# A change to a kernel

A Trainium2 kernel in raw Bass. Each change is traced through the code before it is run; then its result is given, and at the end why.

## The inputs

From the reference program:

~~~python
D_MODEL = 1024
BATCH = 1
SEQ = 512
DEPTH = 2
N_MEM = 256
EPS = 1e-6
D_MIX = D_MODEL
MLA_HEADS = 8
MLA_NOPE = 64
MLA_ROPE = 32
MLA_V = 64
Q_LORA = 256
KV_LORA = 128
ROPE_THETA = 10000.0
Q_BLOCK = 128
MLA_WIDTH = MLA_HEADS * MLA_V
SG_HEADS = 8
SG_WIDTH = D_MIX - MLA_WIDTH
SG_HEAD_DIM = SG_WIDTH // SG_HEADS
CHUNK = 128
MEM_HEADS = 4
MEM_HEAD_DIM = D_MODEL // MEM_HEADS
D_FF = 2816
CONV_W = 3
IN_COLS = Q_LORA + KV_LORA + MLA_ROPE + 2 * SG_WIDTH
kernel_name = "hybrid_mla_gmlp_memory_convffn_encoder"
_drawn_inputs = setup_inputs
def setup_inputs(seed: int = 0) -> dict:
    key = jax.random.key(seed)
    ks = jax.random.split(key, 32)
    def nrm(k, shape, scale):
        return jax.random.normal(k, shape, jnp.float32) * scale
    def gain(k, shape):
        return 1.0 + 0.02 * jax.random.normal(k, shape, jnp.float32)
    L = DEPTH
    x = nrm(ks[0], (BATCH, SEQ, D_MODEL), 1.0)
    mem = nrm(ks[1], (BATCH, N_MEM, D_MODEL), 1.0)
    positions = (jnp.arange(SEQ, dtype=jnp.int32)[None, :]
                 + jax.random.randint(ks[2], (BATCH, 1), 0, 4096, dtype=jnp.int32))
    return {
        "x": x,
        "mem": mem,
        "positions": positions,
        "norm_mix_g": gain(ks[3], (L, D_MODEL)),
        "w_in": nrm(ks[4], (L, D_MODEL, IN_COLS), D_MODEL ** -0.5),
        "q_norm_g": gain(ks[5], (L, Q_LORA)),
        "w_uq": nrm(ks[6], (L, Q_LORA, MLA_HEADS * (MLA_NOPE + MLA_ROPE)), Q_LORA ** -0.5),
        "kv_norm_g": gain(ks[7], (L, KV_LORA)),
        "w_ukv": nrm(ks[8], (L, KV_LORA, MLA_HEADS * (MLA_NOPE + MLA_V)), KV_LORA ** -0.5),
        "sg_ln_g": gain(ks[9], (L, SG_WIDTH)),
        "sg_ln_b": nrm(ks[10], (L, SG_WIDTH), 0.02),
        "sg_w_s": nrm(ks[11], (L, SG_HEADS, CHUNK, CHUNK), 0.5 * CHUNK ** -0.5),
        "sg_b_s": gain(ks[12], (L, SG_HEADS, CHUNK)),
        "out_norm_mla_g": gain(ks[13], (L, MLA_WIDTH)),
        "out_norm_sg_g": gain(ks[14], (L, SG_WIDTH)),
        "w_out": nrm(ks[15], (L, D_MIX, D_MODEL), D_MIX ** -0.5),
        "norm_mem_g": gain(ks[16], (L, D_MODEL)),
        "mem_norm_g": gain(ks[17], (L, D_MODEL)),
        "w_mq": nrm(ks[18], (L, D_MODEL, D_MODEL), D_MODEL ** -0.5),
        "w_mkv": nrm(ks[19], (L, D_MODEL, 2 * D_MODEL), D_MODEL ** -0.5),
        "w_mo": nrm(ks[20], (L, D_MODEL, D_MODEL), D_MODEL ** -0.5),
        "norm_ffn_g": gain(ks[21], (L, D_MODEL)),
        "w_up": nrm(ks[22], (L, D_MODEL, 2 * D_FF), D_MODEL ** -0.5),
        "conv_w": nrm(ks[23], (L, CONV_W, 2 * D_FF), CONV_W ** -0.5),
        "conv_b": nrm(ks[24], (L, 2 * D_FF), 0.02),
        "w_down": nrm(ks[25], (L, D_FF, D_MODEL), D_FF ** -0.5),
        "final_norm_g": gain(ks[26], (D_MODEL,)),
    }
def setup_inputs(seed=0):
    import zlib
    import numpy as np
    out = dict(_drawn_inputs(seed))
    spreads = {}
    factors = {'q_norm_g': 5.062,
     'sg_ln_g': 8.0,
     'sg_ln_b': 8.0,
     'sg_b_s': 4.974,
     'out_norm_mla_g': 3.748,
     'out_norm_sg_g': 3.893,
     'norm_mem_g': 8.0,
     'mem_norm_g': 8.0,
     'norm_ffn_g': 3.752,
     'conv_b': 3.656,
     'final_norm_g': 2.814}
    for name, (base, spread) in spreads.items():
        noise = np.random.default_rng([zlib.crc32(name.encode()), seed]).standard_normal(out[name].shape)
        drawn = base * np.exp(spread * noise) if base else spread * noise
        out[name] = __import__('jax').numpy.asarray(drawn.astype(out[name].dtype))
    for name, factor in factors.items():
        out[name] = (out[name] * factor).astype(out[name].dtype)
    return out
~~~

## The kernel

This version passes the check below. Parts that the changes do not touch are left out, as marked.

~~~python
import numpy as np
from contextlib import ExitStack
import concourse.bass as bass
from concourse import mybir
F32 = mybir.dt.float32
F32R = mybir.dt.float32r
I32 = mybir.dt.int32
ALU = mybir.AluOpType
ACT = mybir.ActivationFunctionType
AXX = mybir.AxisListType.X
P = 128
DEPTH, SEQ, D, N_MEM = 2, 512, 1024, 256
KD = D // P
TT = SEQ // P
EPS = 1e-6
HEADS, NOPE, ROPE, VD = 8, 64, 32, 64
QK = NOPE + ROPE
Q_LORA, KV_LORA = 256, 128
SG, SG_HEADS, SG_HD = 512, 8, 64
# ... lines 20 to 48 left out
NORM_DIM = (D, Q_LORA, KV_LORA, HEADS * VD, D, D, D)
# ... lines 50 to 53 left out
TILE0 = tuple(sum(NORM_TILES[:m]) for m in range(N_NORMS + 1))
ADDS = tuple(n - 1 - (m == MLA) for m, n in enumerate(NORM_TILES))
ADD0 = tuple(sum(ADDS[:m]) for m in range(N_NORMS + 1))
Y_TILES = tuple(0 if m in (MIX, NQ, MEM, FFN) else n for m, n in enumerate(NORM_TILES))
Y0 = tuple(sum(Y_TILES[:m]) for m in range(N_NORMS + 1))
# ... lines 59 to 67 left out
ROUND = 1.5 * 2.0 ** 23
PI_IN = 3.1415925
STAT_STEPS = ((0, 1), (0, 2), (0, 2), (0, 3))
# ... lines 71 to 80 stand in the diff
    def __init__(self, ctx, nc, name, per_layer, start=0):
        self.sem = ctx.enter_context(nc.semaphore(name))
        self.per_layer, self.start = per_layer, start
    def at(self, layer, n, later=0):
        return layer * self.per_layer + (n + self.start + later * self.per_layer)
def encoder_program(nc, blocks_d, xT_d, memT_d, pos_d, par_d, ln_d, gains_d, out_d):
    with ExitStack() as ctx:
        def sb(name, shape, dt=F32):
            return ctx.enter_context(nc.sbuf_tensor(name, shape, dt))
        def sig(name, per_layer, start=0):
            return Signal(ctx, nc, name, per_layer, start)
# ... lines 92 to 97 left out
        arena = sb("arena", [P, 32, SEQ], F32R)
        work = sb("work", [P, 19, SEQ])
# ... lines 100 to 104 left out
        eps = mix_g[:, (DEPTH + 1) * KD + 4:]
        ones = sb("ones", [P, P])
        ident = sb("ident", [P, P])
# ... lines 108 to 114 stand in the diff
        cq_hi, cq_lo = arena[:, 24:26, :], arena[:, 26:28, :]
        ckv_hi, ckv_lo = arena[:, 28:29, :], arena[:, 29:30, :]
        km_hi = arena[:, 0:4, :].rearrange("p a (b n) -> p (a b) n", b=2)
        km_lo = arena[:, 4:8, :].rearrange("p a (b n) -> p (a b) n", b=2)
        vm_hi, vm_lo = arena[:, 8:12, :], arena[:, 12:16, :]
        mt_hi = arena[:, 16:20, :].rearrange("p a (b n) -> p (a b) n", b=2)
        mt_lo = arena[:, 20:24, :].rearrange("p a (b n) -> p (a b) n", b=2)
        qm_hi, qm_lo = arena[:, 16:24, :], arena[:, 24:32, :]
        pm_hi = (h_hi[:, 0:2, :], h_hi[:, 2:4, :])
        pm_lo = (h_lo[:, 0:2, :], h_lo[:, 2:4, :])
        hid_hi, hid_lo = arena[:, 0:12, :], arena[:, 12:24, :]
        u = work[:, 0:4, :]
        memT = work[:, 0:4, :].rearrange("p a (b n) -> p (a b) n", b=2)
        lat_kv, key = work[:, 6, :], work[64:128, 7, :]
        o_mla = work[:, 4:8, :]
        ln_gb = work[:, 6:8, :]
        acc, sq, nv, r0, rs = work[:, 8, :], work[:, 9:11, :], work[:, 11, :], work[:, 12, :], work[:, 13, :]
        nv_kv = work[:, 14, :]
        e = tuple(work[:, t, :] for t in (8, 9, 10, 18))
        em = work[:, 8:10, :].rearrange("p a (b n) -> p (a b) n", b=2)
        qf = work[:, 12:14, :]
        vt = work[:, 14:18, :]
        acc_o, sq_o = work[:, 14, :], work[:, 15:17, :]
        conv = work[:, 0:8, :]
        lin = work[:, 14:18, :]
        vsq = small[:, 0:4]
        vsum, nmean = small[:, 24:28], small[:, 28:32]
        sm_v, sm_r, sm_t = small[:, 32:36], small[:, 36:40], small[:, 40:44]
# ... lines 143 to 149 stand in the diff
        BM = (0, 1, 2, 3)
        BA, BB = (0, 1, 2, 3), (4, 5, 6, 7)
        BS, BT, BO = (6, 7, 5), (4, 5), (6, 7, 4, 5)
        B_PV = 3
# ... lines 154 to 156 left out
        used = sig("used", BLOCKS, SPLIT)
# ... lines 158 to 204 left out
        vh_done = sig("vh_done", 4)
        vl_done = sig("vl_done", 4)
        qp_mm = sig("qp_mm", HEADS)
        kst_done = sig("kst_done", HEADS // 2)
        qh_done = sig("qh_done", HEADS)
        qf_done = sig("qf_done", HEADS)
        ql_done = sig("ql_done", HEADS)
        kh_done = sig("kh_done", HEADS)
        kl_done = sig("kl_done", HEADS // 2)
# ... lines 214 to 217 left out
        exp_done = sig("exp_done", HEADS * TT)
        turned = sig("turned", HEADS * TT)
# ... lines 220 to 226 stand in the diff
        mix_mm = sig("mix_mm", SG_HEADS // 2 - 1)
        gated = sig("gated", SG_HEADS)
        sg_normed = sig("sg_normed", 4)
# ... lines 230 to 259 left out
        def q_bank(h):
            return (4, 6)[h] if h < 2 else 4
# ... lines 262 to 268 stand in the diff
        @block.sync
        def _(sp):
# ... lines 271 to 289 left out
        def _(gp):
# ... lines 291 to 301 left out
            def layer(l):
                def need(s, n):
                    gp.wait_ge(s.sem, s.at(l, n))
                def low(b, i=0, step=0):
                    gp.wait_ge(hi_done.sem, l * BLOCKS + i * step + (b + 1))
                    gp.tensor_tensor(w_lo[:, b % SPLIT, :], raw[:, b % RAW, :], w_hi[:, b % SPLIT, :].bitcast(F32),
                                     ALU.subtract).then_inc(lo_done.sem, 1)
# ... lines 309 to 314 left out
                def query_low(h):
                    need(qh_done, h + 1)
                    gp.tensor_tensor(q_lo[:, h % 2, :], qf[:, h % 2, :], q_hi[:, h % 2, :].bitcast(F32),
                                     ALU.subtract).then_inc(ql_done.sem, 1)
# ... lines 319 to 322 left out
                def gate_norm(t):
# ... lines 324 to 326 left out
                    gp.tensor_tensor(vt[:, t, :], vt[:, t, :], ln_gb[:, 1, :], ALU.add).then_inc(vn_done.sem, 1)
# ... lines 328 to 374 left out
        def _(act):
            act.sem_inc(used.sem, SPLIT)
            act.dma_start(work[64:128, 2, :].bitcast(I32), pos_d.to_broadcast([2 * ROPE, SEQ])).then_inc(const_in, 16)
            def hi(l, m, t, x_tiles, later=0):
# ... lines 379 to 381 left out
                act.activation(h_hi[:, t, :], x[:, t, :], ACT.Copy, scale=g).then_inc(nhi_done.sem, 1)
# ... lines 383 to 393 left out
            def first_hi(t):
                act.wait_ge(*((x_first, 16) if t == 0 else (x_in[t // 2], 16)))
                act.activation(h_hi[:, t, :], x[:, t, :], ACT.Copy, scale=mix_g[:, t:t + 1]).then_inc(nhi_done.sem, 1)
            def layer(l):
                def need(s, n):
                    act.wait_ge(s.sem, s.at(l, n))
                def split(b, i=0, step=0):
# ... lines 401 to 405 left out
                    act.activation(w_hi[:, b % SPLIT, :], raw[:, r, :], ACT.Copy).then_inc(hi_done.sem, 1)
                def split_first():
                    act.wait_ge(used.sem, 1)
                    act.wait_ge(half_in, 16)
                    act.activation(w_hi[:, 0, 0:512], raw[:, 0, 0:512], ACT.Copy).then_inc(half_hi, 1)
                    act.wait_ge(raw_in[0].sem, 16)
                    act.activation(w_hi[:, 0, 512:BLK], raw[:, 0, 512:BLK], ACT.Copy).then_inc(hi_done.sem, 1)
# ... lines 413 to 455 left out
                if l == 0:
                    for t in range(KD):
# ... lines 458 to 462 left out
                        if t == 5:
                            act.wait_ge(trig_dve, 1)
                            act.activation(turn_q[64:128, 0, :], work[64:128, 0, :], ACT.Sin).then_inc(trig_act, 1)
# ... lines 466 to 489 left out
                for j in range(2):
                    act.activation(cq_hi[:, j, :], ps[4 + j][:, :], ACT.Copy, scale=par[:, G_Q + j:G_Q + j + 1])\
# ... lines 492 to 496 left out
                for p in range(2):
                    act.activation(k_hi[64:128, p, :], ps[7][64:128, :], ACT.Copy).then_inc(kpe_hi.sem, 1)
# ... lines 499 to 508 left out
                for t in range(TT):
                    if t < TT - 1:
# ... lines 511 to 517 stand in the diff
                ahead(B_HEAD[0])
                def q_part(h):
                    need(qf_done, h + 1)
                    act.activation(q_hi[:, h % 2, :], qf[:, h % 2, :], ACT.Copy).then_inc(qh_done.sem, 1)
                def k_even(p):
                    block_used(B_HEAD[p])
                    act.activation(k_hi[0:64, 0, :], ps[k_bank(p)][0:64, :], ACT.Copy).then_inc(kh_done.sem, 1)
                    if p > 0:
                        need(kodd_done, p)
                    act.activation(k_odd[:, :], ps[k_bank(p)][64:128, :], ACT.Copy).then_inc(kst_done.sem, 1)
                def k_second(p):
                    need(kst_done, p + 1)
                    act.activation(k_hi[0:64, 1, :], k_odd[:, :], ACT.Copy).then_inc(kh_done.sem, 1)
# ... lines 531 to 536 left out
                def turned_hi(i):
                    need(turned, i + 1)
                    h, t = divmod(i, TT)
                    if t == 0 and h >= 2:
                        need(pv_mm, h - 1)
# ... lines 542 to 552 stand in the diff
                        need(svl_done, 4)
                    if t == 3:
                        need(add_done, ADD0[MLA] + 1)
                    act.activation(acc_o if t == 0 else sq_o[:, (t - 1) % 2, :], o_mla[:, t, :], ACT.Square)\
                        .then_inc(sq_done.sem, 1)
                def gate_turned(f):
                    need(sg_turned, f + 1)
                    act.activation(h_hi[:, 4 + f, :], ps[BT[f % 2]][:, :], ACT.Copy,
# ... lines 561 to 578 left out
                        .then_inc(vg_done.sem, 1)
                act.preload_act_table_set("natural_log_exp_and_others")
                for i in range(HEADS * TT):
# ... lines 582 to 589 stand in the diff
                    if t == 0 and h + 2 < HEADS:
                        q_part(h + 2)
                    if (h, t) in SQUARE_STEPS:
# ... lines 593 to 609 left out
                    if (h, t) == GATED_ROOT:
                        small_root(2)
                    for c in range(TT):
                        if (h, t) == GATED_STEPS[c]:
                            need(gated, SG_HEADS)
                            act.activation(sv_hi[:, c, :], u[:, c, :], ACT.Square, accum_out=gsum[:, c:c + 1])\
                                .then_inc(gated_sq.sem, 1)
                    if h == HEADS - 1:
                        gate_turned(t)
                    if (h, t) in SPLIT_STEPS:
# ... lines 620 to 626 stand in the diff
                his(MLA, lambda t: h_hi[:, t, :], {2: B_OUT + 1})
                ahead(B_OUT + 2)
                squares(MTOK, lambda t: memT[:, t, :], lambda t: need(mem_in, 16) if t == 0 else None)
# ... lines 630 to 634 left out
                def keys(g):
                    block_used(B_MK + 4 * g + 3)
                    for j in range(4):
                        act.activation(km_hi[:, 4 * g + j, :], ps[(BB, BA)[g][j]][:, 0:N_MEM], ACT.Copy)\
                            .then_inc(kmh_done.sem, 1)
                def values(g):
                    block_used(B_MV + 4 * g + 3)
                    for j in range(MT):
                        act.activation(vm_hi[:, 2 * j + g, :], ps[4 + 2 * g + j][:, :], ACT.Copy)\
                            .then_inc(vmh_done.sem, 1)
                def queries(g):
                    for j in range(4):
# ... lines 647 to 650 left out
                        act.activation(qm_hi[:, 4 * g + j, :], ps[(BA, BB)[g][j]][:, :], ACT.Copy)\
# ... lines 652 to 713 left out
                def up_group(half, r, i, step):
# ... lines 715 to 732 left out
                    for j in range(2):
# ... lines 734 to 736 left out
                        act.activation(dst, conv[:, bank + 2 * j:bank + 2 * j + 1, :], ACT.Copy).then_inc(fh_done.sem, 1)
# ... lines 738 to 765 left out
        def _(dve):
# ... lines 767 to 795 left out
            def first_low_halves():
# ... lines 797 to 800 left out
                dve.tensor_tensor(w_lo[:, 0, 512:BLK], raw[:, 0, 512:BLK], w_hi[:, 0, 512:BLK].bitcast(F32),
                                  ALU.subtract).then_inc(lo_done.sem, 1)
# ... lines 803 to 805 left out
            def low_and_add(l, m, t, later=0):
# ... lines 807 to 809 left out
                dve.scalar_tensor_tensor(out=h_lo[:, t, :], in0=x[:, t, :], scalar=g, in1=h_hi[:, t, :].bitcast(F32),
                                         op0=ALU.mult, op1=ALU.subtract).then_inc(nlo_done.sem, 1)
                if t >= 1:
# ... lines 813 to 815 left out
                    dve.tensor_tensor(acc, acc, sq[:, (t - 1) % 2, :], ALU.add).then_inc(add_done.sem, 1)
# ... lines 817 to 824 left out
            def layer_tools(l):
                count = [0]
                def need(s, n):
                    dve.wait_ge(s.sem, s.at(l, n))
# ... lines 829 to 846 left out
                def apply(m, src, hi, lo):
# ... lines 848 to 853 left out
                    for t in range(NORM_TILES[m]):
# ... lines 855 to 857 left out
                        dve.scalar_tensor_tensor(out=lo(t), in0=sq[:, t % 2, 0:n],
                                                 scalar=par[:, GAIN[m] + t:GAIN[m] + t + 1], in1=hi(t).bitcast(F32),
                                                 op0=ALU.mult, op1=ALU.subtract).then_inc(nlo_done.sem, 1)
# ... lines 861 to 866 left out
            def layer(l):
# ... lines 868 to 887 left out
                dve.tensor_scalar(sm_v, ps[1][:, 0:TT], 1.0 / D, EPS, ALU.mult, ALU.add).then_inc(s_v.sem, 1)
# ... lines 889 to 893 left out
                for j in range(2):
                    need(nhi_done, TILE0[NQ] + j + 1)
                    need(sq_done, TILE0[NQ] + j + 1)
                    dve.scalar_tensor_tensor(out=cq_lo[:, j, :], in0=ps[4 + j][:, :], scalar=par[:, G_Q + j:G_Q + j + 1],
                                             in1=cq_hi[:, j, :].bitcast(F32), op0=ALU.mult, op1=ALU.subtract)\
# ... lines 899 to 908 left out
                dve.scalar_tensor_tensor(out=nv, in0=ps[4][:, :], scalar=1.0 / (Q_LORA * SCALE ** 2), in1=nv,
                                         op0=ALU.mult, op1=ALU.add).then_inc(nv_done.sem, 1)
                need(kpe_hi, 2)
                for p in range(2):
                    link(dve.tensor_tensor(k_lo[64:128, p, :], ps[7][64:128, :], k_hi[64:128, p, :].bitcast(F32),
                                           ALU.subtract))
# ... lines 915 to 918 left out
                link(dve.scalar_tensor_tensor(out=rs, in0=rs, scalar=0.5, in1=nv, op0=ALU.mult, op1=ALU.mult))
                link(dve.scalar_tensor_tensor(out=rs, in0=rs, scalar=-1.5, in1=acc, op0=ALU.add, op1=ALU.mult))
# ... lines 921 to 928 stand in the diff
                    if h >= 2:
                        need(ql_done, h - 1)
                    dve.tensor_tensor(qf[:, h % 2, :], ps[q_bank(h)][:, :], turn_q[:, 1, :], ALU.mult)\
                        .then_inc(qf_done.sem, 1)
                def k_even(p):
                    need(kh_done, 2 * p + 1)
                    dve.tensor_tensor(k_lo[0:64, 0, :], ps[k_bank(p)][0:64, :], k_hi[0:64, 0, :].bitcast(F32),
                                      ALU.subtract).then_inc(kl_done.sem, 1)
                def maximum(i, mm, done, scores, minus_scale):
                    c = slice(i % 4, i % 4 + 1)
# ... lines 939 to 942 left out
                def recip(i):
                    c = slice(i % 4, i % 4 + 1)
# ... lines 945 to 950 left out
                def recip_sums(h):
                    need(exp_done, TT * h + TT)
# ... lines 953 to 962 stand in the diff
                        need(add_done, ADD0[MLA] + t - 1)
                    dve.tensor_tensor(acc_o, acc_o, sq_o[:, (t - 1) % 2, :], ALU.add).then_inc(add_done.sem, 1)
                def turned_lo(i):
                    need(pth_done, i + 1)
                    h, t = divmod(i, TT)
                    c = slice(P * t, P * t + P)
                    dve.tensor_tensor(pt_lo[h % 2][:, :, c], ps[i % 2][:, :].rearrange("p (k q) -> p k q", k=TT),
                                      pt_hi[h % 2][:, :, c].bitcast(F32), ALU.subtract).then_inc(ptl_done.sem, 1)
                def gated_heads(n):
                    for s in range(2 * n, 2 * n + 2):
                        if n < SG_HEADS // 2 - 1:
# ... lines 974 to 977 left out
                        dve.scalar_tensor_tensor(out=us, in0=ps[mix_bank(n)][:, (s % 2) * 256:(s % 2) * 256 + 256]
                                                 .rearrange("p (c d) -> p c d", c=TT),
                                                 scalar=par[:, C_BS + s:C_BS + s + 1], in1=us,
                                                 op0=ALU.add, op1=ALU.mult).then_inc(gated.sem, 1)
                def gate_turned(f):
                    need(sgh_done, f + 1)
                    dve.scalar_tensor_tensor(out=h_lo[:, 4 + f, :], in0=ps[BT[f % 2]][:, :],
                                             scalar=par[:, G_SG + f:G_SG + f + 1], in1=h_hi[:, 4 + f, :].bitcast(F32),
                                             op0=ALU.mult, op1=ALU.subtract).then_inc(sgl_done.sem, 1)
                q_part(0)
                k_even(0)
                q_part(1)
                for i in range(4):
# ... lines 991 to 1005 stand in the diff
                        add_square(ADD_STEPS.index((h, t)) + 1)
                    if i == 0:
                        need(vg_done, TT)
                        dve.tensor_scalar(nmean, vsum, -1.0 / SG, None, ALU.mult).then_inc(vmean.sem, 1)
                    if (h, t) == ROOT_STEP:
                        need(vsq_done, TT)
                        dve.tensor_scalar(sm_v, vsq, 1.0 / SG, EPS, ALU.mult, ALU.add).then_inc(s_v.sem, 1)
                        small_root(1)
                    if (h, t) in NORM_STEPS:
                        g = NORM_STEPS.index((h, t))
                        dve.tensor_scalar(vt[:, g, :], vt[:, g, :], nmean[:, g:g + 1], sm_t[:, g:g + 1], ALU.add, ALU.mult)\
                            .then_inc(vs_done.sem, 1)
                    if (h, t) in MIX_STEPS:
                        gated_heads(MIX_STEPS.index((h, t)))
                    if (h, t) == GATED_ROOT:
                        need(gated_sq, TT)
                        dve.tensor_scalar(sm_v, gsum, 1.0 / SG, EPS, ALU.mult, ALU.add).then_inc(s_v.sem, 1)
                        small_root(2)
                    for c in SCALED_STEPS.get((h, t), ()):
                        dve.tensor_scalar(u[:, c, :], u[:, c, :], sm_t[:, c:c + 1], None, ALU.mult).then_inc(sg_normed.sem, 1)
# ... lines 1026 to 1030 left out
                apply(MLA, lambda t: o_mla[:, t, :], lambda t: h_hi[:, t, :], lambda t: h_lo[:, t, :])
                adds(l, MTOK)
                need(used, B_OUT + 4)
                def residual(b_last, banks, t0, tile_mm=None):
                    for j in range(4):
# ... lines 1036 to 1039 left out
                        dve.tensor_tensor(x[:, t0 + j, :], x[:, t0 + j, :], ps[banks[j]][:, :], ALU.add)\
# ... lines 1041 to 1046 left out
                def values_lo(g):
                    for j in range(MT):
                        need(vmh_done, MT * g + j + 1)
                        dve.tensor_tensor(vm_lo[:, 2 * j + g, :], ps[4 + 2 * g + j][:, :],
                                          vm_hi[:, 2 * j + g, :].bitcast(F32), ALU.subtract).then_inc(vml_done.sem, 1)
                for g in range(2):
                    for t in range(4 * g, 4 * g + 4):
                        low_and_add(l, MEM, t)
                    for j in range(4):
                        need(kmh_done, 4 * g + j + 1)
                        dve.tensor_tensor(km_lo[:, 4 * g + j, :], ps[(BB, BA)[g][j]][:, 0:N_MEM],
                                          km_hi[:, 4 * g + j, :].bitcast(F32), ALU.subtract).then_inc(kml_done.sem, 1)
                values_lo(0)
                token_sums(MEM)
                dve.tensor_scalar(sm_v, ps[0][:, 0:TT], 1.0 / D, EPS, ALU.mult, ALU.add).then_inc(s_v.sem, 1)
# ... lines 1062 to 1065 left out
                def queries_lo(g):
                    for j in range(4):
                        need(qmh_done, 4 * g + j + 1)
                        dve.tensor_tensor(qm_lo[:, 4 * g + j, :], ps[(BA, BB)[g][j]][:, :],
                                          qm_hi[:, 4 * g + j, :].bitcast(F32), ALU.subtract).then_inc(qml_done.sem, 1)
# ... lines 1071 to 1073 left out
                def mturned_lo(i):
# ... lines 1075 to 1077 left out
                    dve.tensor_tensor(pm_lo[h % 2][:, :, c], ps[4 + i % 2][:, 0:MT * P].rearrange("p (k q) -> p k q", k=MT),
                                      pm_hi[h % 2][:, :, c].bitcast(F32), ALU.subtract).then_inc(pml_done.sem, 1)
                def outputs(h):
                    for j in range(2):
                        need(omh_done, 2 * h + j + 1)
                        dve.tensor_tensor(qm_lo[:, 2 * h + j, :], ps[6 + j][:, :],
                                          qm_hi[:, 2 * h + j, :].bitcast(F32), ALU.subtract).then_inc(oml_done.sem, 1)
# ... lines 1085 to 1105 left out
                def up_group(half, r, i, step):
# ... lines 1107 to 1113 left out
                    def outer(j, s):
# ... lines 1115 to 1118 left out
                        dve.scalar_tensor_tensor(out=c[:, 1:SEQ], in0=a[:, 0:SEQ - 1], scalar=col(C_W0 + at),
                                                 in1=c[:, 1:SEQ], op0=ALU.mult, op1=ALU.add).then_inc(taps.sem, 1)
                        dve.wait_ge(taps.sem, l * (4 * FT) + i * (8 * step) + (2 * n + 1 + taps.start))
                        dve.scalar_tensor_tensor(out=c[:, 0:SEQ - 1], in0=a[:, 1:SEQ], scalar=col(C_W2 + at),
                                                 in1=c[:, 0:SEQ - 1], op0=ALU.mult, op1=ALU.add).then_inc(taps.sem, 1)
# ... lines 1124 to 1129 left out
                    def low(j):
                        dve.wait_ge(fh_done.sem, l * FT + i * (2 * step) + (2 * g + j + 1))
                        at = bass.ds(i * (2 * step) + (2 * r + j), 1) if step else slice(2 * r + j, 2 * r + j + 1)
                        dve.tensor_tensor(hid_lo[:, at, :], conv[:, bank + 2 * j:bank + 2 * j + 1, :],
                                          hid_hi[:, at, :].bitcast(F32), ALU.subtract).then_inc(fl_done.sem, 1)
# ... lines 1135 to 1168 left out
            for j in range(4):
# ... lines 1170 to 1174 left out
                dve.tensor_tensor(x[:, t, :], x[:, t, :], ps[BA[j]][:, :], ALU.add).then_inc(x_ready.sem, 1)
# ... lines 1176 to 1183 left out
        def _(pe):
# ... lines 1185 to 1187 left out
            def layer(l):
                def need(s, n):
                    pe.wait_ge(s.sem, s.at(l, n))
# ... lines 1191 to 1195 left out
                def product3(out, a_hi, a_lo, b_hi, b_lo, first, last):
                    pe.matmul(out, a_hi, b_hi, start=first, stop=False)
                    pe.matmul(out, a_hi, b_lo, start=False, stop=False)
                    return pe.matmul(out, a_lo, b_hi, start=False, stop=last)
# ... lines 1200 to 1207 left out
                def token_sums(m, bank):
                    need(add_done, ADD0[m + 1])
                    for t in range(TT):
                        last = pe.matmul(ps[bank][:, t:t + 1], acc[:, P * t:P * t + P], ones[:, 0:1], start=True, stop=True)
                    last.then_inc(ssq_tok.sem, 1)
# ... lines 1213 to 1219 left out
                def project(b0, banks, x_hi, x_lo, ready, n=SEQ, cols=None, blocks=4, i=0, step=0,
# ... lines 1221 to 1223 left out
                    for n_kp, kp in enumerate(order):
# ... lines 1225 to 1229 left out
                        for jk, j in turns(len(banks), final):
# ... lines 1231 to 1236 left out
                            last = product3(ps[banks[j]][0:c.stop - c.start, 0:n], wh[:, jk, c], wl[:, jk, c],
                                            x_hi[:, k, 0:n], x_lo[:, k, 0:n],
                                            n_kp == 0 and jk == 0, final and jk == 1)
                            if tile_mm and final and jk == 1 and j < len(banks) - 1:
                                last.then_inc(tile_mm.sem, 1)
                        last.then_inc(used.sem, 1)
                def project_tokens(b0, banks, x_hi, x_lo, ready, between=None, at=2, tile_mm=None):
                    for kp in range(4):
# ... lines 1245 to 1248 left out
                        for jk, j in turns(len(banks), kp == 3):
# ... lines 1250 to 1253 left out
                            last = product3(ps[banks[j]][:, :], x_hi[:, k, c], x_lo[:, k, c],
                                            wh[:, jk, :], wl[:, jk, :], k == 0, k == 7)
                            if tile_mm and k == 7 and j < len(banks) - 1:
                                last.then_inc(tile_mm.sem, 1)
                        last.then_inc(used.sem, 1)
# ... lines 1259 to 1275 left out
                project(B_LAT, BB, h_hi, h_lo, first_inputs,
                        cols=[slice(0, 128), slice(128, 256), slice(256, 384), slice(320, 448)],
# ... lines 1278 to 1283 left out
                for t in range(TT):
                    c = slice(P * t, P * t + P)
                    last = product3(ps[BB[t]][:, :], ckv_hi[:, 0, c], ckv_lo[:, 0, c], wh[:, 0, :], wl[:, 0, :],
                                    True, True)
                    if t < TT - 1:
                        last.then_inc(wv_mm.sem, 1)
                last.then_inc(used.sem, 1)
                def q_proj(h):
                    b = B_HEAD[h // 2]
                    if h % 2 == 0:
                        block_ready(b)
                    wh, wl = halves(b, BLK)
                    if h >= 2:
                        need(qf_done, h)
                    else:
                        need(vl_done, 2 * h + 1)
                    for k in range(2):
                        c = slice((2 * k + h % 2) * P, (2 * k + h % 2) * P + P)
                        last = product3(ps[q_bank(h)][:, :], wh[:, 0, c], wl[:, 0, c], cq_hi[:, k, :], cq_lo[:, k, :],
                                        k == 0, k == 1)
                    last.then_inc(qp_mm.sem, 1)
                def k_proj(p):
                    b = B_HEAD[p]
# ... lines 1307 to 1313 stand in the diff
                             True, True).then_inc(used.sem, 1)
                def scores(i):
                    h, t = divmod(i, TT)
                    if t == 0:
                        need(*((kodd_done, h // 2 + 1) if h % 2 else (kl_done, h // 2 + 1)))
                        need(ql_done, h + 1)
                    if i == 0:
                        need(qf_done, 2)
                    elif i == 2:
                        need(kst_done, 1)
                    if i >= 3:
                        need(exp_done, i - 2)
                    c = slice(P * t, P * t + P)
                    product3(ps[BS[i % 3]][:, :], q_hi[:, h % 2, c], q_lo[:, h % 2, c],
                             k_hi[:, h % 2, :], k_lo[:, h % 2, :], True, True).then_inc(score_mm.sem, 1)
                def turn(i):
                    need(exp_done, i + 1)
                    need(*((ptl_done, i - 1) if i >= 2 else (vg_done, 4)))
                    for k in range(TT):
                        last = pe.transpose(ps[i % 2][:, P * k:P * k + P], e[i % 4][:, P * k:P * k + P], ident[:, :])
                    last.then_inc(turned.sem, 1)
                def attend(h, ks=range(TT)):
                    if ks[0] == 0:
# ... lines 1337 to 1346 stand in the diff
                    need(hrec_done, h + 1)
# ... lines 1348 to 1360 stand in the diff
                    last.then_inc(spread.sem, 1)
                def mix(n):
                    if n == 0:
                        block_ready(B_WS)
                        need(svl_done, 4)
# ... lines 1366 to 1374 stand in the diff
                    for s in range(2 * n, 2 * n + 2):
                        c = slice(SG_HD * s, SG_HD * s + SG_HD)
                        out = ps[mix_bank(n)][:, (s % 2) * 256:(s % 2) * 256 + 256].rearrange("p (c d) -> p c d", c=TT)
                        last = product3(out, wh[:, s, :], wl[:, s, :], sv_hi[:, :, c], sv_lo[:, :, c], True, True)
# ... lines 1379 to 1391 stand in the diff
                    need(add_done, ADD0[MLA + 1])
                    pe.matmul(ps[0][:, :], ones[:, :], acc_o, start=True, stop=False)
                    need(sq_done, TILE0[MLA + 1])
                    pe.matmul(ps[0][:, :], ones[:, :], sq_o[:, 0, :], start=False, stop=True).then_inc(ssq_done.sem, 1)
                def output_mixed(k, js=range(4)):
# ... lines 1397 to 1402 left out
                    for j in js:
                        if k == 4:
                            need(*((exp_done, HEADS * TT) if j < 2 else (sgl_done, j + 1)))
                        c = slice(P * j, P * j + P)
                        last = product3(ps[BO[j]][:, :], wh[:, k % 2, c], wl[:, k % 2, c], h_hi[:, k, :], h_lo[:, k, :],
                                        k == 4, k == 3)
                    if k % 2 == 1 and js[-1] == 3:
                        last.then_inc(used.sem, 1)
# ... lines 1411 to 1419 left out
                for i in range(HEADS * TT):
                    h, t = divmod(i, TT)
# ... lines 1422 to 1434 stand in the diff
                    if (h, t) in MIX_STEPS:
                        mix(MIX_STEPS.index((h, t)))
# ... lines 1437 to 1440 left out
                spread_sums(HEADS - 1)
# ... lines 1442 to 1452 left out
                project(B_MK, BB, mt_hi, mt_lo, normed(MTOK), n=N_MEM)
# ... lines 1454 to 1463 left out
                def mscores(i):
# ... lines 1465 to 1471 left out
                    c = slice(P * t, P * t + P)
                    for k in range(2):
                        f = 2 * h + k
                        last = product3(ps[BM[i % 4]][:, 0:N_MEM], qm_hi[:, f, c], qm_lo[:, f, c],
                                        km_hi[:, f, :], km_lo[:, f, :], k == 0, k == 1)
                    last.then_inc(mscore_mm.sem, 1)
                def mturn(i):
                    need(mprob_done, i + 1)
                    need(*((pml_done, i - 1) if i >= 2 else (qml_done, 5 + i)))
                    for k in range(MT):
                        last = pe.transpose(ps[4 + i % 2][:, P * k:P * k + P], em[:, i % 4, P * k:P * k + P], ident[:, :])
                    last.then_inc(mturned.sem, 1)
                def mattend(h):
                    need(pml_done, TT * h + TT)
                    need(*((oml_done, 2 * h) if h >= 1 else (qml_done, 8)))
                    for j in range(2):
                        f = 2 * h + j
                        c = slice((f % 4) * P, (f % 4) * P + P)
                        for k in range(MT):
                            at = 2 * k + f // 4
                            last = product3(ps[6 + j][:, :], vm_hi[:, at, c], vm_lo[:, at, c],
                                            pm_hi[h % 2][:, k, :], pm_lo[h % 2][:, k, :], k == 0, k == MT - 1)
                        last.then_inc(mpv_mm.sem, 1)
# ... lines 1495 to 1498 left out
                def output_part(k):
# ... lines 1500 to 1504 left out
                    for j in range(4):
# ... lines 1506 to 1508 left out
                        last = product3(ps[BA[j]][:, :], wh[:, k % 2, c], wl[:, k % 2, c], qm_hi[:, k, :],
                                        qm_lo[:, k, :], k == 0, k == KD - 1)
                    if k % 2 == 1:
                        last.then_inc(used.sem, 1)
# ... lines 1513 to 1645 left out
~~~

## The check

Each version is built for the chip and then run in the instruction-level simulator with its race detector on. The run must end, and the outputs must be finite and agree with the reference within bounds. A version can fail by a data race, a semaphore race, a deadlock, NaN or inf, wrong values, a read of memory that it has not written, or a refusal by the build. The simulator fills memory that was never written with NaN and refuses most reads of bytes that still belong to an earlier tile. The race detector takes semaphore waits and drains, with what follows from them, as order. Queue order serves between TensorE's matmuls and transposes, except in the row-tile case below; on another engine it does not order a compute instruction's write after an earlier compute instruction's read, whatever the distance. It also counts as data races, when nothing orders them, two engines on one PSUM bank and 32-partition quadrant, reads included; two matmuls from different row tiles of one tiling mode into one bank and quadrant; and two Pool instructions in which different Q7 cores both read or both write the same 16 partitions, the cores being counted from each operand's start partition. A wait on an engine's compute instruction covers its earlier compute instructions. Most reads of SBUF or PSUM bytes last written under another tensor's name are refused, padding included.

## Change 1, to the kernel above

~~~diff
--- before.py
+++ after.py
@@ -71,10 +71,10 @@
 ROOT_STEP = (1, 0)
 NORM_STEPS = ((1, 0), (1, 1), (1, 2), (1, 3))
 SPLIT_STEPS = ((2, 0), (2, 1), (2, 2), (2, 3))
-MIX_STEPS = ((3, 2), (3, 3), (4, 3), (5, 1))
-GATED_STEPS = ((5, 2), (5, 3), (5, 3), (6, 0))
-GATED_ROOT = (6, 1)
-SCALED_STEPS = {(6, 2): (0, 1), (6, 3): (2, 3)}
+MIX_STEPS = ((4, 1), (5, 0), (5, 1), (5, 3))
+GATED_STEPS = ((6, 0), (6, 0), (6, 1), (6, 1))
+GATED_ROOT = (6, 2)
+SCALED_STEPS = {(6, 3): (0, 1, 2, 3)}
 SQUARE_STEPS = ((4, 3), (5, 3), (7, 1))
 ADD_STEPS = ((6, 1), (7, 2))
 class Signal:
@@ -108,7 +108,8 @@
         pairs = sb("pairs", [P, P])
         small = sb("small", [P, 96])
         q_hi, q_lo, k_hi, k_lo = (arena[:, 2 * i:2 * i + 2, :] for i in range(4))
-        v_hi, v_lo = arena[:, 8:12, :], arena[:, 12:16, :]
+        v_pair = arena[:, 8:16, :].rearrange("p (k a) n -> p k (a n)", k=TT).rearrange("p k (h s d) -> p k h s d", s=2, d=VD)
+        v_hi, v_lo = v_pair[:, :, :, 0, :], v_pair[:, :, :, 1, :]
         pt_hi = (arena[:, 16:20, :], h_hi[:, 0:4, :])
         pt_lo = (arena[:, 20:24, :], h_lo[:, 0:4, :])
         sv_hi, sv_lo = h_hi[:, 4:8, :], h_lo[:, 4:8, :]
@@ -143,7 +144,7 @@
         mx, nmx, sums, rin = small[:, 44:48], small[:, 48:52], small[:, 52:56], small[:, 56:60]
         low_score = small[:, 64:68]
         rs_tok, gsum = small[:, 60:64], small[:, 68:72]
-        rsum = work[0:64, 11, :]
+        part = work[0:64, 11, :]
         hsum, hrec = small[:, 80:88], small[:, 88:96]
         ms, nms = small[:, 72:76], small[:, 76:80]
         ps = [ctx.enter_context(nc.psum_tensor(f"ps{i}", [P, SEQ], F32)) for i in range(8)]
@@ -220,7 +221,8 @@
         pth_done = sig("pth_done", HEADS * TT)
         ptl_done = sig("ptl_done", HEADS * TT)
         pv_mm = sig("pv_mm", HEADS)
-        rsum_done = sig("rsum_done", HEADS)
+        part_done = sig("part_done", HEADS)
+        whole_done = sig("whole_done", HEADS)
         hrec_done = sig("hrec_done", HEADS)
         spread = sig("spread", HEADS)
         o_done = sig("o_done", HEADS)
@@ -262,7 +264,7 @@
         def k_bank(p):
             return 5 if p == 0 else 2
         def mix_bank(n):
-            return 2 if n < SG_HEADS // 2 - 1 else 4
+            return 2 if n == 1 else 4
         def sum_bank(h):
             return 2 if h < HEADS - 1 else 1
         block = ctx.enter_context(nc.Block())
@@ -511,7 +513,8 @@
                         need(wv_mm, t + 1)
                     else:
                         block_used(B_WV)
-                    act.activation(v_hi[:, t, :], ps[BB[t]][:, :], ACT.Copy).then_inc(vh_done.sem, 1)
+                    act.activation(v_hi[:, t], ps[BB[t]][:, :].rearrange("p (h d) -> p h d", d=VD), ACT.Copy)\
+                        .then_inc(vh_done.sem, 1)
                 for t in range(TT):
                     act.activation(u[:, t, :], ps[BA[t]][:, :], ACT.Gelu_apprx_tanh, scale=rs_tok[:, t:t + 1])\
                         .then_inc(u_done.sem, 1)
@@ -542,11 +545,11 @@
                     act.activation(pt_hi[h % 2][:, :, P * t:P * t + P],
                                    ps[i % 2][:, :].rearrange("p (k q) -> p k q", k=TT), ACT.Copy)\
                         .then_inc(pth_done.sem, 1)
-                def copy_sums(h):
-                    need(spread, h + 1)
+                def copy_part(h):
+                    need(pv_mm, h + 1)
                     if h > 0:
                         need(o_done, h)
-                    act.activation(rsum, ps[sum_bank(h)][0:64, :], ACT.Copy).then_inc(rsum_done.sem, 1)
+                    act.activation(part, ps[B_PV][64:128, :], ACT.Copy).then_inc(part_done.sem, 1)
                 def square_output(t):
                     need(o_done, 2 * t + 2)
                     if t == 0:
@@ -582,8 +585,8 @@
                     h, t = divmod(i, TT)
                     if i + 3 < HEADS * TT:
                         exps(i + 3)
-                    if t == 1 and h >= 1:
-                        copy_sums(h - 1)
+                    if t == 3 and h >= 1:
+                        copy_part(h - 1)
                     turned_hi(i)
                     if t == 0 and h == 0:
                         ahead(B_HEAD[1])
@@ -620,7 +623,7 @@
                         g = SPLIT_STEPS.index((h, t))
                         need(vn_done, g + 1)
                         act.activation(sv_hi[:, g, :], vt[:, g, :], ACT.Copy).then_inc(svh_done.sem, 1)
-                copy_sums(HEADS - 1)
+                copy_part(HEADS - 1)
                 square_output(3)
                 act.dma_start(memT, memT_d).then_inc(mem_in.sem, 16)
                 wide_root(MLA, 0)
@@ -921,8 +924,9 @@
                 link(dve.tensor_tensor(turn_q[:, 1, :], turn_q[:, 0, :], rs, ALU.mult))
                 for t in range(TT):
                     need(vh_done, t + 1)
-                    dve.tensor_tensor(v_lo[:, t, :],
-                                      ps[BB[t]][:, :], v_hi[:, t, :].bitcast(F32), ALU.subtract)\
+                    dve.tensor_tensor(v_lo[:, t],
+                                      ps[BB[t]][:, :].rearrange("p (h d) -> p h d", d=VD), v_hi[:, t].bitcast(F32),
+                                      ALU.subtract)\
                         .then_inc(vl_done.sem, 1)
                 def q_part(h):
                     need(qp_mm, h + 1)
@@ -953,10 +957,12 @@
                     c = slice(4 * (h % 2), 4 * (h % 2) + 4)
                     dve.reciprocal(hrec[:, c], hsum[:, c]).then_inc(hrec_done.sem, 1)
                 def attended(h):
-                    need(rsum_done, h + 1)
-                    need(pv_mm, h + 1)
-                    dve.tensor_tensor(o_mla[64 * (h % 2):64 * (h % 2) + 64, h // 2, :], ps[B_PV][0:64, :], rsum, ALU.mult)\
-                        .then_inc(o_done.sem, 1)
+                    need(part_done, h + 1)
+                    dve.tensor_tensor(part, ps[B_PV][0:64, :], part, ALU.add).then_inc(whole_done.sem, 1)
+                    need(whole_done, h + 1)
+                    need(spread, h + 1)
+                    dve.tensor_tensor(o_mla[64 * (h % 2):64 * (h % 2) + 64, h // 2, :], ps[sum_bank(h)][0:64, :], part,
+                                      ALU.mult).then_inc(o_done.sem, 1)
                 def add_square(t):
                     need(sq_done, TILE0[MLA] + t + 1)
                     if t >= 2:
@@ -991,15 +997,15 @@
                     amax(i)
                 for i in range(HEADS * TT):
                     h, t = divmod(i, TT)
-                    if t == 2 and h % 2 == 0 and h + 2 < HEADS:
+                    if t == 1 and h % 2 == 0 and h + 2 < HEADS:
                         k_even((h + 2) // 2)
                     if i + 4 < HEADS * TT:
                         amax(i + 4)
                     if t == 0 and h + 2 < HEADS:
                         q_part(h + 2)
+                    turned_lo(i)
                     if t == 3 and h >= 1:
                         attended(h - 1)
-                    turned_lo(i)
                     if t == 2:
                         recip_sums(h)
                     if (h, t) in ADD_STEPS:
@@ -1307,7 +1313,7 @@
                     wh, wl = halves(b, BLK)
                     c = slice(4 * P, 4 * P + 2 * NOPE)
                     if p > 1:
-                        need(rsum_done, 2 * p - 2)
+                        need(o_done, 2 * p - 3)
                     elif p == 0:
                         need(vl_done, 2)
                     product3(ps[k_bank(p)][:, :], wh[:, 0, c], wl[:, 0, c], ckv_hi[:, 0, :], ckv_lo[:, 0, :],
@@ -1337,10 +1343,13 @@
                         need(ptl_done, TT * h + TT)
                         if h > 0:
                             need(o_done, h)
-                    c = slice(VD * h, VD * h + VD)
                     for k in ks:
-                        last = product3(ps[B_PV][0:VD, :], v_hi[:, k, c], v_lo[:, k, c],
-                                        pt_hi[h % 2][:, k, :], pt_lo[h % 2][:, k, :], k == 0, k == TT - 1)
+                        both = v_pair[:, k, h, :, :].rearrange("p s d -> p (s d)")
+                        if k < TT - 1:
+                            pe.matmul(ps[B_PV][:, :], both, pt_hi[h % 2][:, k, :], start=k == 0, stop=False)
+                        pe.matmul(ps[B_PV][0:VD, :], v_hi[:, k, h, :], pt_lo[h % 2][:, k, :], start=False, stop=False)
+                        if k == TT - 1:
+                            last = pe.matmul(ps[B_PV][:, :], both, pt_hi[h % 2][:, k, :], start=False, stop=True)
                     if ks[-1] == TT - 1:
                         last.then_inc(pv_mm.sem, 1)
                 def spread_sums(h):
@@ -1348,13 +1357,12 @@
                     if h == HEADS - 1:
                         need(ptl_done, HEADS * TT)
                     elif h > 0:
-                        need(rsum_done, h)
-                    if h in (0, 2, 4):
+                        need(o_done, h)
+                    if h in (1, 3, 5):
                         need(kl_done, h // 2 + 2)
                         need(kst_done, h // 2 + 2)
-                    mixed_heads = 2 * sum(m < (h + 1, 0) for m in MIX_STEPS[:3])
-                    if mixed_heads:
-                        need(gated, mixed_heads)
+                    if h == MIX_STEPS[1][0] - 1:
+                        need(gated, 4)
                     for t in range(TT):
                         c = 4 * (h % 2) + t
                         last = pe.transpose(ps[sum_bank(h)][0:64, P * t:P * t + P], hrec[:, c:c + 1].to_broadcast([P, 64]), ident[:, :])
@@ -1366,9 +1374,9 @@
                     else:
                         need(gated, 2 * n)
                     if mix_bank(n) == 4:
-                        need(qf_done, HEADS)
+                        need(qf_done, min(MIX_STEPS[n][0] + 3, HEADS))
                     else:
-                        need(rsum_done, MIX_STEPS[n][0])
+                        need(o_done, MIX_STEPS[n][0] - 1)
                         need(kl_done, MIX_STEPS[n][0] // 2 + 2)
                         need(kst_done, MIX_STEPS[n][0] // 2 + 2)
                     wh, wl = halves(B_WS, P)
@@ -1379,13 +1387,14 @@
                     last.then_inc((mix_mm if n < SG_HEADS // 2 - 1 else used).sem, 1)
                 def turn_gated(f):
                     if f == 0:
-                        need(sg_normed, 4)
                         need(qf_done, HEADS)
                     elif f == 1:
                         need(exp_done, HEADS * TT - 2)
                     else:
                         need(sgl_done, f - 1)
                     for t in range(TT):
+                        if f == 0:
+                            need(sg_normed, t + 1)
                         last = pe.transpose(ps[BT[f % 2]][:, P * t:P * t + P], u[:, t, P * f:P * f + P], ident[:, :])
                     last.then_inc(sg_turned.sem, 1)
                 def output_sums():
@@ -1422,13 +1431,13 @@
                     if i + 4 < HEADS * TT:
                         scores(i + 4)
                     turn(i)
-                    if t == 0 and h >= 1:
-                        spread_sums(h - 1)
                     if i == 0:
                         q_proj(2)
                     if t in (1, 2) and h >= 1:
                         attend(h - 1, range(2 * t - 2, 2 * t))
-                    if t == 1 and h % 2 == 0 and h + 2 < HEADS:
+                    if t == 2 and h >= 1:
+                        spread_sums(h - 1)
+                    if t == 0 and h % 2 == 0 and h + 2 < HEADS:
                         k_proj((h + 2) // 2)
                     if t == 3 and h + 3 < HEADS:
                         q_proj(h + 3)
~~~

### Trace

1. Hunks in order.
- Step tables: mix moves to (4,1), (5,0), (5,1), (5,3), with later gated-square and scaling steps.
- `v_pair` interleaves v_hi and v_lo per head in arena 8:16.
- `rsum` becomes `part`, work[0:64, 11]. `rsum_done` becomes `part_done` and `whole_done`.
- `mix_bank`: only n == 1 uses bank 2; 0, 2 and 3 use bank 4.
- ACT: v_hi is written in the new layout, and `copy_part` runs at t == 3, reading bank 3 rows 64:128.
- DVE: v_lo layout, a new `attended`, `k_even` at t == 1, and `attended` after `turned_lo`.
- PE: the waits in k_proj, spread_sums, mix and turn_gated change; attend uses two matmuls per k; spread moves to t == 2 and k_proj to t == 0.

2. Layout. arena[:, 8:16, :] is 8 x 512 per partition. With k=4 this is 4 x 1024, and 1024 = 8 heads x 2 x 64. `both` is [P, 2, 64] contiguous, so 128 columns. v_hi[:, t] is [P, 8, 64], matching the rearranged bank. ACT and DVE together fill all 8 x 512. The shapes agree.

3. attend. At k=0, `both` has start=True on all 128 rows of bank 3, which clears all four quadrants. Then v_hi x pt_lo accumulates on rows 0:64. At k=3 the pt_lo product comes first and `both` closes with stop=True. Rows 0:64 hold hi·hi + hi·lo, and rows 64:128 hold lo·hi. Their sum equals the former product3. The arithmetic holds.

4. attended(h). ACT writes `part` after pv_mm h+1 and o_done h. DVE adds bank 3 rows 0:64 after part_done h+1, waits on its own whole_done, then waits on spread h+1 and multiplies. Each DVE instruction has one PSUM input. The next attend waits o_done, so bank 3 is safe from both readers. All operands start at partition 0 or 64, and the output at 64*(h%2), which is legal.

5. Does that loop deadlock? For head h-1, PE finishes attend and spread at (h,2). ACT copies at (h,3) and DVE multiplies at (h,3) after turned_lo. PE needs this o_done at (h+1,1). There is no cycle. The last head runs copy_part(7) after the loop, with spread_sums(7) after PE's loop.

6. k chain deadlock? DVE k_even(p) at (h,1) precedes amax(4h+5) and needs kh_done 2p+1. ACT's call to its own k_even is in left-out lines. If it stood at (h,1) after exps(4h+4), its maximum was issued at DVE (h,0) and all is well. A place at (h,2) would close a cycle through exps(4h+5). The line is not printed, so no verdict rests on it.

7. Bank 2 between k_proj and spread. `if t == 0 and h % 2 == 0 and h + 2 < HEADS: k_proj((h + 2) // 2)` gives p=1 at (0,0), p=2 at (2,0) and p=3 at (4,0), all into bank 2. DVE reads it in k_even(p), which makes kl_done p+1. The spreads are spread(0) at (1,2), spread(1) at (2,2), spread(2) at (3,2), spread(3) at (4,2).
- spread(0): hrec_done 1 comes from DVE (0,2), after k_even(1) at (0,1). That covers the DVE read.
- spread(1) at i=10: the last writer of bank 2 is k_proj(2) at i=8, so kl_done must reach 3. The code has `if h in (1, 3, 5): need(kl_done, h // 2 + 2)`, and 1 // 2 + 2 = 2. That is the count for p=1. kst_done is 2 as well.

8. Does another wait cover it? Needed is something later than DVE's k_even(2), issued at i=9 before amax(13).
- scores(14) needs exp_done 12, that is exps(11), issued at ACT i=8; its maximum is DVE i=7.
- turn(10) needs exp_done 11 and ptl_done 9, which is turned_lo(8), DVE i=8.
- attend(1) at (2,1) needs ptl_done 8 and o_done 1; its second half waits for nothing.
- spread(1) needs hrec_done 2 (DVE i=6) and o_done 1 (DVE i=7).
- scores(12) needs kodd_done 2 and ql_done 4, both for earlier p or heads.

None reaches DVE i=9. The PE transposes write ps[2][0:64] while DVE's `k_lo[0:64, 0, :], ps[k_bank(p)][0:64, :]` read is unordered. spread(3) at (4,2) repeats this: it needs 4 and asks for 3. For bank and quadrant pairs, the Trainium skill's PSUM page says a PE write beside a reader on another engine is a collision and needs a semaphore.

9. Bank 4 between mix(0) and q_proj(7). mix(0) at (4,1) writes bank 4 after qf_done 7, which is q_part(6) at DVE (4,0), so entry is fine. DVE gated_heads(0) reads bank 4 at i=17 after turned_lo(17). q_proj(7) at PE (4,3), i=19, writes bank 4 with only `need(qf_done, h)` = 7, made at i=16. turn(19) needs ptl_done 18, which is turned_lo(17), issued just before gated_heads(0). scores(23) needs exp_done 21, from amax at DVE i=16. spread(3) has no gated wait, since only h == 4 does. So this pair is unordered as well.

10. Remaining places. mix(1) at (5,0) waits o_done 4, kl_done 4 and gated 2; spread(4) waits gated 4. mix(2) waits qf_done 8 and gated 4; mix(3) waits gated 6. turn_gated(0) waits sg_normed tile by tile; sg_normed's last count implies all gated reads. These hold.

11. Weighing. Layout and arithmetic are sound. Step 7 gives a missing order in bank 2 at layer 0, step (2,2), from an off-by-one count. Step 9 gives a second in bank 4. Both lack order on every schedule, and the race detector needs no unlucky timing. The hidden ACT placement leaves some room for a hang. The forecast is a data race on PSUM bank 2.

Verdict before the run: it fails with a data race (chance of passing: 6 in 100).

### Result

The version failed with a data race.

~~~text
PsumBankConflict: PSUM bank conflict (core 0): PE WRITE(ps2) and the earlier Activation READ(ps2) both use PSUM bank 2, partitions 0-31, and nothing orders them: the earlier instruction is Activation instruction #110 and engine PE is only synchronized with Activation instructions through #105.
Prior Instruction I-746 : ACT Activation wait:S[used]>=20 out=[dt.float32r@arena_set+2048:[[16384, 64], [1, 512]]] in=[dt.float32@ps2_set:[[512, 64], [1, 512]], 0, 1, 0] func=ActivationFunctionType.Copy  update:S[kh_done]++1
Current Instruction I-6783 :  PE Matmult wait:S[kst_done]>=2 out=[dt.float32@ps2_set:[[512, 64], [1, 128]]] in=[dt.float32@ident_set:[[128, 128], [1, 128]], dt.float32@small_set+92:[[96, 128], [0, 64]]] start_tensor_calc=True stop_tensor_calc=True is_transpose=True tile_size=(128, 64) tile_position=(0, 0) 
~~~

## Trying a fix

Step 7 found it. The transposes read `small_set+92`, an odd head's `hrec` columns, after `kst_done` >= 2: spread(1) over the bank 2 that `k_even(2)`, Activation #110, still reads; PE knows Activation through #105. Counts 3 and 4 are owed. Step 9's bank 4 gap needs `gated` 2.

~~~diff
--- before.py
+++ after.py
@@ -1302,4 +1302,6 @@
                     if h >= 2:
                         need(qf_done, h)
+                        if h == MIX_STEPS[0][0] + 3:
+                            need(gated, 2)
                     else:
                         need(vl_done, 2 * h + 1)
@@ -1359,7 +1361,7 @@
                     elif h > 0:
                         need(o_done, h)
-                    if h in (1, 3, 5):
-                        need(kl_done, h // 2 + 2)
-                        need(kst_done, h // 2 + 2)
+                    if h in (1, 3):
+                        need(kl_done, h // 2 + 3)
+                        need(kst_done, h // 2 + 3)
                     if h == MIX_STEPS[1][0] - 1:
                         need(gated, 4)
~~~

spread(1) and spread(3) now wait for both readers of k_proj(2) and k_proj(3), and q_proj(7) waits for the two gated heads in bank 4. DVE reaches those reads at steps 9, 17 and 17, before PE needs them at 10, 18 and 19, so no cycle appears. Head 5 must not ask for a fifth count, which a layer of four never gives. Left-out lines, such as weight block reuse, may still hide a second race. Chance of passing: 83 in 100.

The patched version passed the check.

The run confirms that the two mended guards together leave no race the check sees, and that counts 3 and 4 add no deadlock; the patched version was not run on a chip. The patch cures the fault and keeps the change. PE gives up running ahead of these reads. `kl_done` at 3 and 4 already covers both reads of rows 0 to 63, since DVE's `k_even` waits for `kh_done`; `kst_done` adds only a read of rows 64 to 127, which the transposes do not write. The try's argument against a cycle counts DVE's steps alone: ACT's call of `k_even`, which gives `kh_done` and `kst_done`, stands in left-out lines, so for that part only the passing run speaks. No run tested the `gated` wait alone.

## Why change 1 failed

The deciding rule, in the check and in the Trainium skill's PSUM page, is that a TensorE write and a ScalarE read must not meet in one bank and quadrant. Before the change, `k_proj(2)` at (2,1) was first followed in bank 2 by `spread_sums(2)` at (3,0), guarded with 2 // 2 + 2 = 3. A chip is exposed too: a collision error, or scores' keys overwritten before they are copied. How often the timing overlaps is not run.

The trace in hindsight. Step 7 decided it, and step 8's recount of other waits holds. Step 7 followed the DVE reader of the bank; the message names ACT's earlier read of the same rows, left open by the same count. The same slip at `spread_sums(3)` is mended in the patched version.

Step 9's bank 4 pair, `gated_heads(0)` against `q_proj(7)`, also recounts as unordered; it was not shown by a run, since the first conflict stopped the check. The patched version closes it with `need(gated, 2)` in `q_proj(7)`.

Step 5 places PE's need of `o_done` at (h+1,1), which is not always the first: `k_proj(2)`, `k_proj(3)` and `mix(1)` wait for it already at (h+1,0), with h = 1, 3 and 4. That is still after DVE's (h,3), so the step's conclusion stands.

Step 6 rested on left-out lines for ACT's `k_even`; the patched version, with that placement unchanged, shows no deadlock in the simulator.

To carry over. When a change moves a producer and a later reuser of one PSUM bank to other loop steps, list the issue order again and recompute, for each reuse, which producer's readers the wait count covers. A guard with the old index formula can name the previous round.
